# A change to a kernel

A Trainium2 kernel in Tile. Each change is traced through the code before it is run; then its result is given, and at the end why.

## The inputs

From the reference program:

~~~python
D_MODEL = 1024
BATCH = 1
SEQ = 512
DEPTH = 2
CHUNK = 64
NORM_EPS = 1e-6
FFN_HALF = 0.5
D_FF = 2816
A_HEAD_DIM = 64
A_WIDTH = D_MODEL // 2
A_HEADS = A_WIDTH // A_HEAD_DIM
W_LORA = 64
A_LORA = 64
G_LORA = 128
GN_EPS = 64e-5
A_PROJ = 3 * A_WIDTH + W_LORA + A_LORA + G_LORA
A_SPLITS = (A_WIDTH, 2 * A_WIDTH, 3 * A_WIDTH, 3 * A_WIDTH + W_LORA,
            3 * A_WIDTH + W_LORA + A_LORA)
B_WIDTH = D_MODEL // 2
B_BLOCKS = 8
B_BLOCK_DIM = B_WIDTH // B_BLOCKS
CONV_WIDTH = 4
LRU_C = 8.0
IN_PROJ = A_PROJ + 2 * B_WIDTH
C_HEAD_DIM = 64
C_HEADS = D_MODEL // C_HEAD_DIM
C_WIDTH = C_HEADS * C_HEAD_DIM
Q_BLOCK = 128
HEAD_DIM = 64
A_GROUPS = 4
A_WIDTH_2 = A_GROUPS * HEAD_DIM
A_CHUNK = 128
B_HEADS = 4
B_WIDTH_2 = B_HEADS * HEAD_DIM
RET_CHUNK = 128
ROPE_BASE = 10000.0
C_HEADS_2 = 8
C_KV_HEADS = 2
C_WIDTH_2 = C_HEADS_2 * HEAD_DIM
C_KV_WIDTH = C_KV_HEADS * HEAD_DIM
CMP_BLOCK = 32
CMP_STRIDE = 16
SEL_BLOCK = 64
N_SEL = 8
WINDOW = 512
CONV_WIDTH_2 = 3
def setup_inputs(seed=0):
    out = dict(first_inputs(seed))
    for name, value in second_inputs(seed + 1).items():
        if name != "x":
            out[name + "_2"] = value
    return out
def setup_inputs(seed=0):
    import zlib
    import numpy as np
    out = dict(_drawn_inputs(seed))
    spreads = {}
    factors = {'l0_k_k': 3.532, 'l0_gate_a_b': 8.0, 'l0_gate_x_b': 8.0}
    for name, (base, spread) in spreads.items():
        noise = np.random.default_rng([zlib.crc32(name.encode()), seed]).standard_normal(out[name].shape)
        drawn = base * np.exp(spread * noise) if base else spread * noise
        out[name] = __import__('jax').numpy.asarray(drawn.astype(out[name].dtype))
    for name, factor in factors.items():
        out[name] = (out[name] * factor).astype(out[name].dtype)
    return out
~~~

## The kernel

This version passes the check below. Parts that the changes do not touch are left out, as marked.

~~~python
from contextlib import ExitStack
import numpy as np
import concourse.bass as bass
import concourse.tile as tile
from concourse import mybir
from concourse._compat import with_exitstack
F32 = mybir.dt.float32
F32R = mybir.dt.float32r
AF = mybir.ActivationFunctionType
ALU = mybir.AluOpType
ADD, SUB, MUL, MAX, MIN = ALU.add, ALU.subtract, ALU.mult, ALU.max, ALU.min
P = 128
T = 512
D = 1024
DFF = 2816
# ... lines 16 to 20 left out
HALVES = (slice(0, 256), slice(256, 512))
FULL = slice(0, T)
# ... lines 23 to 55 left out
def hybrid_tables():
# ... lines 57 to 69 left out
    dec = [np.where(diff >= 0, np.exp(g * np.maximum(diff, 0)), 0.0) for g in lg]
# ... lines 71 to 75 left out
    tab = np.concatenate([cos, sin] + dec + [zeta] + xi + [perm, neg]
# ... lines 77 to 83 left out
class Net:
# ... lines 85 to 87 left out
        self.psum = ctx.enter_context(tc.tile_pool(name="ps", bufs=8, space=bass.MemoryType.PSUM))
# ... lines 89 to 94 left out
    def A(self, dt=F32):
        return self.pool.tile([P, T], dt, name=self.name("a"), tag="A", bufs=A_BUFS)
# ... lines 97 to 101 left out
    def PS(self):
        return self.psum.tile([P, T], F32, name=self.name("p"), tag="ps", bufs=8)
# ... lines 104 to 108 left out
    def tt(self, out, a, b, op):
        self.nc.vector.tensor_tensor(out, a, b, op=op)
    def stt(self, out, a, s, b, op0, op1):
        self.nc.vector.scalar_tensor_tensor(out, a, s, b, op0=op0, op1=op1)
    def ts(self, out, a, s1, op0, s2=None, op1=None):
        if op1 is None:
            self.nc.vector.tensor_scalar(out, a, s1, None, op0=op0)
        else:
            self.nc.vector.tensor_scalar(out, a, s1, s2, op0=op0, op1=op1)
    def mm(self, out, lhsT, rhs, start=True, stop=True, skip=False):
        self.nc.tensor.matmul(out, lhsT, rhs, start=start, stop=stop, skip_group_check=skip)
    def split(self, src):
        hi, lo = self.A(F32R), self.A(F32R)
        self.nc.scalar.copy(hi, src)
# ... lines 123 to 135 left out
    def load_cols(self, entries):
# ... lines 137 to 150 left out
        total = sum(n for _, n in groups)
        dst = self.pool.tile([P, total], F32, name=self.name("cols"))
        work, base = [], 0
        for parts, n in groups:
# ... lines 155 to 157 left out
            work.append(lambda parts=parts, n=n, base=base: self.fill_cols(dst, parts, n, base))
            base += n
        return work
    def fill_cols(self, dst, parts, n, base):
        st = self.pool.tile([P, P], F32, name=self.name("cst"), tag="cst", bufs=4)
        for name, ap, lo, take, at in parts:
            self.nc.sync.dma_start(st[at:at + take, :], ap[lo:lo + take, :])
        ps = self.PS()
        self.nc.tensor.transpose(ps[:, :n], st[:n, :], self.const("ident")[:n, :n])
        self.nc.vector.tensor_copy(dst[:, base:base + n], ps[:, :n])
        for name, ap, lo, take, at in parts:
            if name.endswith("_post_g") and "ffn" in name:
                g = dst[:, base + at:base + at + take]
                self.ts(g, g, 0.5, MUL)
# ... lines 172 to 174 left out
    def weave(self, *gens):
        todo = [[0.0, i, 1.0 / n, x] for i, (x, n) in enumerate(gens)]
# ... lines 177 to 181 left out
    def wsplit(self, w, k0, nk, segs, rows=None, pairs=False):
        ncols = sum(n for _, n in segs)
# ... lines 184 to 187 left out
        for c0, n in segs:
            if rows is None:
# ... lines 190 to 192 left out
            else:
                for ps, src in rows(w, k0, nk, c0, n):
# ... lines 195 to 197 left out
        if pairs:
            for g in range(2):
                src = raw[:, :m].rearrange("p (k g r d) -> p g k r d", g=2, r=4, d=64)[:, g]
                dst = [z[:, :m].rearrange("p (k r g d) -> p g k r d", g=2, r=4, d=64)[:, g] for z in (hi, lo)]
                self.nc.scalar.copy(dst[0], src)
                self.tt(dst[1], src, dst[0].bitcast(F32), SUB)
        else:
            self.nc.scalar.copy(hi[:, :m], raw[:, :m])
# ... lines 206 to 212 left out
    def chunks(self, w, segs, kt, kc=4, rows=None, pairs=False, start=0):
        for k0 in range(start, kt, kc):
            nk = min(kc, kt - k0)
            parts = [self.wsplit(w, k0, nk, [seg], rows, pairs) for seg in segs]
# ... lines 217 to 219 left out
    def all_chunks(self, *args, **kw):
        return [x for part in self.chunks(*args, **kw) for x in part]
# ... lines 222 to 227 left out
    def gemm_steps(self, w, segs, rhs, kc=4, begun=None, **kw):
        kt = len(rhs)
        psl, k0 = begun or ([None for _, n in segs for _ in range(n // P)], 0)
        for part in self.chunks(w, segs, kt, kc, start=k0, **kw):
            for n in range(len(psl)):
                for k, tiles in part:
                    if k == 0:
                        psl[n] = self.PS()
                    self.three(psl[n], tiles[n], rhs[k], FULL, k == 0, k == kt - 1)
                    yield
        yield psl
    def advance(self, gen, n):
        for _ in range(n):
# ... lines 241 to 243 left out
    def begin(self, w, segs, rhs, out, kc=4, **kw):
        psl = [self.PS() for _, n in segs for _ in range(n // P)]
        out.append((psl, len(rhs)))
        for part in self.chunks(w, segs, len(rhs), kc, **kw):
            for n, ps in enumerate(psl):
                for k, tiles in part:
                    self.three(ps, tiles[n], rhs[k], FULL, k == 0, False)
                yield
    def by_halves(self, w, segs, rhs, **kw):
        kt = len(rhs)
        ws = list(self.all_chunks(w, segs, kt, **kw))
        for sl in HALVES:
            psl = [self.PS() for _ in ws[0][1]]
            for k, tiles in ws:
                for ps, wt in zip(psl, tiles):
                    self.three(ps[:, :256], wt, rhs[k], sl, k == 0, k == kt - 1)
                    yield
            yield sl, psl
    def opening(self, start, rhs):
# ... lines 263 to 265 left out
        psl = [self.PS() for _ in ws[0][1]]
# ... lines 267 to 272 left out
    def gemm_tok(self, w, segs, rhs):
        kt = len(rhs)
        ncols = sum(n for _, n in segs)
        psl = [self.PS() for _ in range(NTT)]
        kc = 1024 // ncols
        for k0 in range(0, kt, kc):
            nk = min(kc, kt - k0)
            hi, lo = self.wsplit(w, k0, nk, segs)
            for j in range(NTT):
                js = slice(j * P, (j + 1) * P)
                for k in range(nk):
                    xh, xl = rhs[k0 + k]
                    first, last = (k0 + k == 0), (k0 + k == kt - 1)
# ... lines 286 to 291 left out
    def tok_pair(self, ws, rhs, jj):
        ps = self.PS()
        for k in range(KD):
            hi, lo = ws[k // 4]
            xh, xl = rhs[k]
            for u in range(2):
                js = slice((2 * jj + u) * P, (2 * jj + u + 1) * P)
                us = slice(u * 256, u * 256 + 256)
# ... lines 300 to 304 left out
    def column_tile(self, w, c0, rhs, every=4):
        ps = self.PS()
        for part in self.chunks(w, [(c0, P)], KD, kc=8):
            for k, (tile_,) in part:
# ... lines 309 to 311 left out
    def token_sums(self, accs, ps):
        n = 0
        for parts in accs:
            for j in range(parts[0].shape[1] // P):
                for i, acc in enumerate(parts):
# ... lines 317 to 323 left out
    def rstd(self, parts, eps, ps):
        ps = self.token_sums([parts], ps)
        v = self.S(4)[:, :ps.shape[1]]
        self.ts(v, ps, eps, ADD)
# ... lines 328 to 336 left out
        ps = ps[:, :dg.shape[1]]
# ... lines 338 to 347 left out
    def load_x(self, x):
        self.x = []
        rows = []
        for j in range(NTT):
# ... lines 352 to 354 left out
            rows.append(h)
        for k in range(KD):
            ps = self.PS()
            for j in range(NTT):
                self.nc.tensor.transpose(ps[:, j * P:(j + 1) * P],
                                         rows[j][k // 4][:, (k % 4) * P:(k % 4 + 1) * P],
                                         self.const("ident"))
            xt = self.A()
            (self.nc.scalar.copy if k % 2 else self.nc.vector.tensor_copy)(xt, ps)
            self.x.append(xt)
    def stats_steps(self):
# ... lines 366 to 368 left out
        ps = self.PS()
        r = self.rstd([acc], 1e-6, ps)
        self.columns = r
        dg = self.diagonal(r)
        yield
        R = self.A()
        self.nc.scalar.copy(R, self.spread(dg, ps))
        yield r, R
    def feed_gain(self, gname):
        def feed(k, sl, hi, lo):
            g = self.col(gname, k)
            self.act(hi[:, sl], self.x[k][:, sl], AF.Identity, scale=g)
            self.stt(lo[:, sl], self.x[k][:, sl], g, hi.bitcast(F32)[:, sl], MUL, SUB)
        return feed
    def feed_mod(self, l, o):
        def feed(k, sl, hi, lo):
            h = self.A()[:, sl]
            self.ts(h, self.x[k][:, sl], self.col(f"mod{l}", o + 8 + k), MUL, self.col(f"mod{l}", o + k), ADD)
            self.nc.scalar.copy(hi[:, sl], h)
            self.tt(lo[:, sl], h, hi.bitcast(F32)[:, sl], SUB)
        return feed
    def feed_all(self, feed):
        rhs = [(self.A(F32R), self.A(F32R)) for _ in range(KD)]
# ... lines 392 to 394 left out
    def postnorm(self, w, rhs, gname, feed, start, rows=None, begun=()):
# ... lines 396 to 398 left out
        for b in range(0, full, 2):
            done = begun[b // 2] if b // 2 < len(begun) else None
            for i, ps in enumerate(self.gemm(w, [(b * P, min(2, full - b) * P)], rhs, rows=rows, begun=done)):
                acc = self.accumulate(acc, ps)
                y = self.A()
                self.ts(y, ps, self.col(gname, b + i), MUL)
                ys.append(y)
        ys += [self.A() for _ in range(nl)]
        nxt = []
        last = self.by_halves(w, [(full * P, nl * P)], rhs, kc=8 // nl, rows=rows)
        first = self.opening(start, nxt)
        def statistics(sl, psl):
            part = acc[:, sl]
            for i, ps in enumerate(psl):
                sq = self.A()[:, sl]
                self.act(sq, ps[:, :256], AF.Square)
                self.tt(sq, part, sq, ADD)
                part = sq
                self.ts(ys[full + i][:, sl], ps[:, :256], self.col(gname, full + i), MUL)
            yield
            dg = self.diagonal(self.rstd([part], 1e-6, psl[0]))
# ... lines 420 to 430 left out
    def tail(self, last, first, statistics, operands):
        def along(work, sl, psl):
            steps = statistics(sl, psl)
            next(steps)
            self.advance(work, 4)
            next(steps)
            self.advance(work, 7)
# ... lines 438 to 442 left out
        R = along(first, sl, psl)
# ... lines 444 to 448 left out
    def hidden(self, w, rhs, psl, evacuate, between=None):
        steps = [(0, 2), (2, 1), (3, 1)] + [(b, 2) for b in range(4, KF, 2)]
        hid, last = [], []
        for b, n in steps:
            if b:
                work = self.gemm_steps(w, [(b * P, n * P), (DFF + b * P, n * P)], rhs, kc=8 // n)
                if b == 3 and between:
                    self.advance(work, 6)
                    next(between)
                    hid += evacuate(*last.pop(0))
                psl = self.complete(work)
# ... lines 460 to 484 left out
    def head_rsqrt(self, sqs, ones, value, op):
        n = len(sqs)
        ps = self.PS()
        for j in range(NTT):
            for p in range(n):
                o = (j * n + p) * 2
                self.mm(ps[:, o:o + 2], sqs[p][:, j * P:(j + 1) * P], self.const(ones))
        v, r = self.S(32), self.S(32)
        self.ts(v[:, :8 * n], ps[:, :8 * n], value, op)
        self.nc.gpsimd.tensor_tensor(r[:, :8 * n], v[:, :8 * n], self.const("mhalf")[:, :8 * n], op=ALU.pow)
        yield
        es = []
        for p in range(n):
            e = self.A()
            self.nc.vector.tensor_copy(
                e.rearrange("p (j h d) -> p j h d", j=NTT, h=2),
                r[:, :8 * n].rearrange("p (j q h) -> p q j h", j=NTT, q=n)[:, p].unsqueeze(3).to_broadcast([P, NTT, 2, 64]))
            es.append(e)
        yield
        out = []
        for p in range(n):
            ps = self.PS()
            for j in range(NTT):
                self.nc.tensor.transpose(ps[:, j * P:(j + 1) * P], es[p][:, j * P:(j + 1) * P], self.const("ident"))
            out.append(ps)
        return out
    def mixer0(self, rhs, psl, feed, start):
        nc, t = self.nc, self.t
        L = "l0_"
        w_in = t[L + "w_in"]
        tab = [self.A() for _ in range(2)]
        for i in range(2):
            nc.sync.dma_start(tab[i], t["rwkv_tab"][:, i * T:(i + 1) * T])
        mask = [tab[i // 8][:, i % 8 * 64:i % 8 * 64 + 64] for i in range(10)]
        strict, eye, level, level0T = mask[0], mask[1], mask[2:8], mask[8]
        incl = tab[1][:, 2 * 64:2 * 64 + P]
        w2a2 = self.A()
        nc.gpsimd.dma_start(w2a2[0:64, :], t[L + "w2"])
        nc.gpsimd.dma_start(w2a2[64:128, :], t[L + "a2"])
        g2 = self.A()
        nc.gpsimd.dma_start(g2, t[L + "g2"])
        onemu = self.pool.tile([P, 14], F32, name="onemu")
        self.ts(onemu, self.col(L + "mu", 0, 14), -1.0, MUL, 1.0, ADD)
        half = self.pool.tile([P, 16], F32, name="halves")
        for i, nm in enumerate(("w0", "a0", "k_a")):
            self.ts(half[:, i * 4:i * 4 + 4], self.col(L + nm, 0, 4), 0.5, MUL)
        self.ts(half[:, 12:], half[:, 8:12], -1.0, MUL, 1.0, ADD)
        hcol = lambda i, p: half[:, i * 4 + p:i * 4 + p + 1]
        c = float(np.exp(-0.5))
        q4 = [slice(i * P, (i + 1) * P) for i in range(4)]
        both = [slice(0, 64), slice(64, 128)]
        v3 = lambda z: z.rearrange("p (c t) -> p c t", t=64)
        over = lambda m, n: m.unsqueeze(1).to_broadcast([P, n, 64])
        reset = self.A()
        nc.gpsimd.tensor_copy(v3(reset), over(mask[9], 8))
        got = {}
        def shift(n, ps):
            p_, o = self.A(), self.A()
            self.tt(p_, ps, R, MUL)
            self.act(o, p_, AF.Identity, scale=onemu[:, n:n + 1])
            self.stt(o[:, 1:], p_[:, :T - 1], self.col(L + "mu", n), o[:, 1:], MUL, ADD)
            got[n] = o
        def project(*tiles):
            for n in tiles:
                for ps in self.column_tile(w_in, n * P, rhs, 2):
                    yield
                shift(n, ps)
                yield
        def exhaust(gen):
            for _ in gen:
                pass
        ahead = [self.column_tile(w_in, n * P, rhs) for n in (0, 8)]
        aps = [next(z) for z in ahead]
        steps = self.stats_steps()
        next(steps)
        next(ahead[0], None)
        _, R = next(steps)
        next(ahead[1], None)
        for n, ps in zip((12, 13, 4, 5), psl):
            shift(n, ps)
        lo, glo = got[12], got[13]
        self.act(lo[0:64, :], lo[0:64, :], AF.Tanh)
        self.act(glo, glo, AF.Tanh, scale=0.5)
        self.ts(glo, glo, 0.5, MUL, 0.5, ADD)
# ... lines 569 to 575 stand in the diff
                nc.tensor.transpose(ps[:, q4[j]], src[:, q4[j]], self.const("ident"))
            o = self.A()
            nc.scalar.copy(o, ps)
            return o
        def quadrants(ps, lhs, rhs_):
            for n in range(8):
                for rows in both:
                    self.mm(ps[rows, n * 64:n * 64 + 64], lhs(rows, n), rhs_(rows, n))
        def cells(tile_):
            return lambda rows, n: tile_[rows, n * 64:n * 64 + 64]
        def token_cells(tile_):
            return lambda rows, n: tile_[rows, n % 4 * P + n // 4 * 64:n % 4 * P + n // 4 * 64 + 64]
        ready = {}
        def prepare(p):
            sl = slice(p * P, (p + 1) * P)
            r, k, v = got.pop(p), got.pop(4 + p), got.pop(8 + p)
            ps = self.PS()
            self.mm(ps, w2a2[0:64, sl], lo[0:64, :])
            cs = self.A()
            self.act(cs, ps, AF.Tanh, bias=hcol(0, p), scale=0.5)
            self.ts(cs, cs, 0.5, MUL, 0.5, ADD)
            ps = self.PS()
            self.mm(ps, w2a2[64:128, sl], lo[64:128, :])
            th = self.A()
            self.act(th, ps, AF.Tanh, bias=hcol(1, p), scale=0.5)
            sq = self.A()
            self.act(sq, k, AF.Square, scale=self.col(L + "k_k", p))
            yield
            rs, = yield from self.head_rsqrt([sq], "blkind", 1e-24, MAX)
            yield
            pr, ip, k_h = self.A(), self.A(), self.A()
            nc.vector.tensor_tensor_scan(pr, reset, cs, 0.0, MUL, ADD)
            self.act(ip, pr, AF.Exp, scale=c)
            self.act(pr, pr, AF.Exp, scale=-c)
            self.ts(k_h, th, hcol(2, p), MUL, hcol(3, p), ADD)
            self.tt(k_h, k_h, k, MUL)
            yield
            self.stt(k, k, self.col(L + "k_k", p), rs, MUL, MUL)
            self.stt(th, th, 1.0, k, ADD, MUL)
            self.stt(th, th, 0.5, ip, MUL, MUL)
            self.tt(ip, k_h, ip, MUL)
            yield
            self.stt(k_h, k_h, self.col(L + "r_k", p), r, MUL, MUL)
            prv = v3(pr)
            self.stt(v3(k)[:, :, 1:], v3(k)[:, :, 1:], -1.0, prv[:, :, :63], MUL, MUL)
            self.ts(v3(k)[:, :, 0:1], v3(k)[:, :, 0:1], -1.0, MUL)
            self.tt(r, r, pr, MUL)
            yield
            ready[p] = k, th, ip, k_h, r, v, pr
        def pair(p):
            at, bt, kt, rk, rt[p], v, pr = ready.pop(p)
            prv = v3(pr)
            W, AK = self.A(), self.A()
            for lt, o in ((bt, W), (kt, AK)):
                for h in range(2):
                    ps = self.PS()
                    for n in range(8):
                        cs_ = slice(n * 64, n * 64 + 64)
                        self.mm(ps[both[n % 2], n // 2 * 64:n // 2 * 64 + 64], lt[both[h], cs_], at[both[h], cs_])
                    self.tt(v3(o[:, h * 256:h * 256 + 256]), v3(ps[:, :256]), over(strict, 4), MUL)
            yield
            X, Z, Q = self.A(), self.A(), self.A()
            wt = []
            for h in range(2):
                wt.append(self.PS())
                for n in range(8):
                    cs_ = slice(n * 64, n * 64 + 64)
                    self.mm(wt[h][both[n % 2], n // 2 * 64:n // 2 * 64 + 64], at[both[h], cs_], bt[both[h], cs_])
            self.tt(v3(Z), v3(W), over(level0T, 8), MUL)
            self.tt(v3(Z), v3(Z), over(eye, 8), ADD)
            for h in range(2):
                self.tt(v3(X[:, h * 256:h * 256 + 256]), v3(wt[h][:, :256]), over(level[0], 4), MUL)
            self.tt(v3(X), v3(X), over(eye, 8), ADD)
            nc.gpsimd.tensor_copy(plall[:, p * 8:p * 8 + 8].unsqueeze(2), prv[:, :, 63:64])
            pl = prv[:, :, 63:64].to_broadcast([P, 8, 64])
            held = {}
            def beside(l):
                if l == 1:
                    held["at"] = tokens(at)
                    v_t[p] = tokens(v)
                elif l in (2, 3):
                    h = l - 2
                    if h == 0:
                        RB[p], held["rk"] = [], []
                    for lt, dst in ((bt, RB[p]), (kt, held["rk"])):
                        ps = self.PS()
                        for j in range(4):
                            self.mm(ps[:, q4[j]], lt[both[h], q4[j]], rt[p][both[h], q4[j]])
                        o = self.A()
                        self.tt(o.rearrange("p (q t) -> p q t", t=P), ps.rearrange("p (q t) -> p q t", t=P),
                                incl.unsqueeze(1).to_broadcast([P, 4, P]), MUL)
                        dst.append(o)
                elif l == 4:
                    ps = self.PS()
                    for j in range(4):
                        for h in range(2):
                            self.mm(ps[both[h], q4[j]], v_t[p][:, j * P + h * 64:j * P + h * 64 + 64],
                                    held["rk"][h][:, q4[j]])
                    Y[p] = self.A()
                    nc.scalar.copy(Y[p], ps)
                    held["rk"] = None
                    ps = self.PS()
                    self.mm(ps, self.const("blk"), rk)
                    self.tt(rk, v, ps, MUL)
                    bonus[p] = rk
# ... lines 681 to 687 stand in the diff
                self.tt(v3(Q), v3(ps), over(level[l], 8), MUL)
                beside(l)
                yield
                if l < 5:
                    ps = self.PS()
                    quadrants(ps, cells(Z), cells(Q))
                    self.tt(X, X, ps, ADD)
                ps = self.PS()
                quadrants(ps, cells(Q), cells(Z))
                self.tt(Z, Z, ps, ADD)
                yield
            ps = self.PS()
            quadrants(ps, cells(AK), token_cells(v_t[p]))
            akv = Q
            nc.scalar.copy(akv, ps)
            GT[p] = self.A()
            for u, rows in enumerate(both):
                ps = self.PS()
                for j in range(4):
                    for h in range(2):
                        self.mm(ps[both[h], j * 64:j * 64 + 64], held["at"][rows, j * P + h * 64:j * P + h * 64 + 64],
                                Z[rows, h * 256 + j * 64:h * 256 + j * 64 + 64])
                nc.scalar.copy(GT[p].rearrange("p (j u t) -> p u j t", u=2, t=64)[:, u], v3(ps[:, :256]))
            yield
            ps = self.PS()
            quadrants(ps, cells(Z), cells(akv))
            H[p] = self.A()
            nc.scalar.copy(H[p], ps)
            yield
        yb, outs, scanned = {}, {}, set()
# ... lines 718 to 752 stand in the diff
        def norm(p):
            assert p in scanned
            d, sq = Y[p], self.A()
            ps = self.PS()
            self.mm(ps, self.const("blk_64"), d)
            self.tt(d, d, ps, SUB)
            self.act(sq, d, AF.Square)
            yield
            rs, = yield from self.head_rsqrt([sq], "blkind_64", 64e-5, ADD)
            yield
            ps = self.PS()
            self.mm(ps, g2[:, p * P:(p + 1) * P], glo)
            self.stt(d, d, self.col(L + "lnx_g", p), rs, MUL, MUL)
            self.stt(d, d, self.col(L + "lnx_b", p), bonus[p], ADD, ADD)
            self.tt(d, d, ps, MUL)
            outs[p] = self.split(d)
            yield
        def chain(*gens):
            for x in gens:
                yield from x
        conv, recurrence, gated = self.rglru(w_in, rhs, R, yb)
        def rows_(w_, k0, nk, c0, n):
            v = w_[(T if k0 < 4 else 0):, :]
            k0 %= 4
            return [(slice(0, P), v[k0 * P:(k0 + nk) * P, c0:c0 + n].rearrange("(k p) c -> p k c", p=P))]
        w_out, begun, mix = t[L + "w_out"], [], []
        def first(b):
            assert len(yb) == 4
            if not mix:
                mix.extend(self.split(yb[i]) for i in range(4))
            while len(mix) - 4 in outs:
                mix.append(outs[len(mix) - 4])
            assert len(begun) == b // 2
            yield from self.begin(w_out, [(b * P, 2 * P)], mix, begun, rows=rows_)
        parts = {"P": (pair, 14), "A": (prepare, 8), "s": (scan, 18), "n": (norm, 6), "c": (conv, KD // 2), "p": (project, KD // 2),
                 "r": (recurrence, 1), "g": (gated, KD // 2), "b": (first, 4)}
        def stream(names):
            for x in names:
                yield from parts[x[0]][0](int(x[1:]))
        for plan in ("A0/p1 p9",
                     "P0*0.88/A1/c0 p6 c1 r0 p2 r1 p10 c2*0.90",
                     "P1/A2*0.99/s0 n0/c3 p7 p3 r2 p11 r3*0.90",
                     "P2/A3*1.12/s1 n1*1.25/g1 g0*0.80",
                     "P3/s2 n2*1.25/g2 g3",
                     "s3 n3*1.10/b0 b2*0.81"):
            streams = [(x + "*1").split("*")[:2] for x in plan.split("/")]
            self.weave(*[(stream(x.split()), float(f) * sum(parts[y[0]][1] for y in x.split())) for x, f in streams])
        mix += [outs[i] for i in range(len(mix) - 4, 4)]
        return self.postnorm(w_out, mix, L + "mix_post_g", feed, start, rows_, begun)
    def rglru(self, w_in, rhs, R, yb):
        nc, t, L = self.nc, self.t, "l0_"
        gates_w = []
        gws = self.pool.tile([P, 1024], F32, name="gws", tag="H", bufs=2)
        nc.gpsimd.memset(gws, 0.0)
        for i, nm in enumerate(("gate_a_w", "gate_x_w")):
            gw = gws[:, i * T:(i + 1) * T]
            gv = gw.rearrange("p (b c) -> p b c", c=P)
            src = t[L + nm].rearrange("(b u) i j -> u i b j", u=2)
            for u in range(2):
                nc.gpsimd.dma_start(gv[u * 64:(u + 1) * 64, :, u * 64:(u + 1) * 64], src[u])
            gates_w.append(gw)
        s8 = self.softplus_neg(self.col(L + "lambda", 0, 4), 8.0)
        n8, gb = self.S(4), self.S(4)
        self.ts(n8, s8, -1.0, MUL)
        self.ts(gb, self.col(L + "gate_x_b", 0, 4), 0.5, MUL)
        hs, conv = {}, {}
        def convolved(p):
            for ps in self.column_tile(w_in, (14 + p) * P, rhs, 2):
                yield
            x_, xc = self.A(), self.A()
            self.tt(x_, ps, R, MUL)
            self.ts(xc, x_, self.col(L + "conv_w", 12 + p), MUL, self.col(L + "conv_b", p), ADD)
            for i in range(3):
                sh = 3 - i
                self.stt(xc[:, sh:], x_[:, :T - sh], self.col(L + "conv_w", 4 * i + p), xc[:, sh:], MUL, ADD)
            conv[p] = x_, xc
            yield
        def recurrence(p):
            x_, xc = conv.pop(p)
            gt = []
            for i, gw in enumerate(gates_w):
# ... lines 834 to 842 left out
            self.stt(u, u, 1.0, xc, ADD, MUL)
# ... lines 844 to 846 left out
            self.stt(th, xc, 1.0, th, ADD, MUL)
            self.act(th, th, AF.Sqrt)
            self.stt(th, th, 0.5, u, MUL, MUL)
# ... lines 850 to 862 left out
    def softplus_neg(self, lam, scale):
        S = lambda: self.S(4)
# ... lines 865 to 867 left out
        self.ts(den, e, 2.0, ADD)
# ... lines 869 to 872 left out
        self.ts(acc, z2, 1.0 / (2 * n + 1), MUL, 1.0 / (2 * n - 1), ADD)
        for j in range(n - 1, 0, -1):
            self.tt(acc, acc, z2, MUL)
            self.ts(acc, acc, 1.0 / (2 * j - 1), ADD)
        self.tt(acc, acc, z, MUL)
        self.ts(mx, lam, -1.0, MUL, 0.0, MAX)
        out = S()
        self.stt(out, acc, 2.0, mx, MUL, ADD)
        self.ts(out, out, scale, MUL)
        return out
    def mixer1(self, rhs, psl, feed, start):
# ... lines 884 to 887 left out
        def query(ps, scale):
            o = self.A()
            self.stt(o, ps, scale, R, MUL, MUL)
            yield
            a, b = self.A(F32R), self.A(F32R)
            nc.scalar.copy(a, o)
            nc.scalar.copy(b[lower], a[lower])
# ... lines 895 to 897 left out
        def key(ps):
# ... lines 899 to 901 left out
            a, b, l0, l1 = (self.A(F32R) for _ in range(4))
            nc.gpsimd.memset(l0[lower].bitcast(F32), 0.0)
            nc.gpsimd.memset(l1[upper].bitcast(F32), 0.0)
            nc.scalar.copy(a, o)
            self.tt(l0[upper], o[upper], a.bitcast(F32)[upper], SUB)
            self.tt(l1[lower], o[lower], a.bitcast(F32)[lower], SUB)
            nc.scalar.copy(b[lower], a[lower])
            nc.vector.tensor_copy(b[upper], a[lower])
            nc.scalar.copy(a[lower], a[upper])
            return a, b, l0, l1
        upper, lower = slice(0, 64), slice(64, 128)
# ... lines 913 to 922 left out
        def values(b, jj, ps):
            o = self.A()
            for u in range(2):
                us = slice(u * 256, u * 256 + 256)
# ... lines 927 to 931 left out
        for part in first:
            next(part)
# ... lines 934 to 937 left out
        _, R = next(steps)
# ... lines 939 to 942 left out
        for p in range(2):
            for _ in opened(p):
                pass
        consts = [self.A(F32R) for _ in range(1)]
        tri, low = consts[0][:, :P], consts[0][:, P:2 * P]
        nc.vector.tensor_copy(consts[0][:, :256], self.consts[:, slice(CONST_OFF["tri"][0], CONST_OFF["tri"][0] + 256)])
        self.tc.keep_in_program_order(nc.scalar.preload_act_table_set("natural_log_exp_and_others"))
        val = lambda p, j, h: v[p // 2, j][:, (p % 2) * P + h * 64:(p % 2) * P + h * 64 + 64]
        more = [["q2", "k2"], [], ["q3", "k3"], ["v1"], ["q4", "w1"], ["k4"], ["v2"], ["w2"], ["q5"], ["k5"],
                ["q6", "v3"], ["k6", "w3"], ["q7"], ["k7"], [], []]
        mix = []
        heads = [(p, h) for p in range(KD) for h in range(2)]
        def work(s):
            return [project(int(n), "qk".index(kind)) if kind in "qk" else products(int(n), "vw".index(kind))
                    for kind, n in (more[s] if s < len(more) else [])]
        before, atts, units, begun = None, [], work(0), []
        for s, (p, h) in enumerate(heads + [(None, None)]):
# ... lines 960 to 975 left out
            for unit in units:
                for _ in unit:
                    pass
            units = work(s + 1)
            for unit in units[:1]:
                next(unit)
            if s == len(heads) - 1:
                for _ in self.begin(t[L + "w_out"], [(0, 2 * P)], mix, begun):
                    pass
            if len(atts) == 2:
# ... lines 986 to 991 left out
                nc.scalar.copy(hi, out)
# ... lines 993 to 997 left out
    def stick(self, q, k, h, masks):
# ... lines 999 to 1002 left out
        ps = [self.PS(), self.PS(), self.PS()]
        z = view(ps)
        for i in (1, 3, 2, 0):
            at = slice(i * P, (i + 1) * P)
# ... lines 1007 to 1010 left out
        sp = [self.A() for _ in range(3)]
        hi, lo = [self.A(F32R) for _ in range(3)], [self.A(F32R) for _ in range(3)]
# ... lines 1013 to 1019 left out
        for x in (1, 2, 0):
            self.stt(sp[x][:, :wid[x]], ps[x][:, :wid[x]], 0.0, es[x], MAX, ADD)
# ... lines 1022 to 1024 left out
        for i in order:
            nc.scalar.copy(h_[i], s_[i])
# ... lines 1027 to 1029 left out
        att = [self.A() for _ in range(3)]
# ... lines 1031 to 1039 left out
    def modulation(self, l):
# ... lines 1041 to 1044 left out
        def piece(b, k):
            if b == 0 and k == 0:
                self.act(cond, self.col("c", 0, 8), AF.Tanh, scale=0.5)
                self.ts(cond, cond, 0.5, MUL, 0.5, ADD)
# ... lines 1049 to 1051 left out
            if k == 0:
                held["acc"] = self.pool.tile([P, 1024], F32, name=self.name("acc"), tag="H", bufs=2)
                self.ts(held["acc"], raw, cond[:, 0:1], MUL)
            else:
                self.stt(held["acc"], raw, cond[:, k:k + 1], held["acc"], MUL, ADD)
            if k == KD - 1:
# ... lines 1058 to 1066 left out
                if b in (1, 4):
                    self.ts(m, m, 1.0, ADD)
# ... lines 1069 to 1079 left out
    def post_ln(self, w, rhs, l, gate, ln, nxt, start, rows=None, begun=()):
# ... lines 1081 to 1085 left out
        def differ():
            ds.append(self.A())
            self.stt(ds[-1], self.x[len(ds) - 1], DN_ALPHA, pivot, MUL, SUB)
        def add(k, ps, sl=FULL):
            d = ds[k][:, sl]
            self.stt(d, ps, self.col(f"mod{l}", gate + k), d, MUL, ADD)
            return d
        def centred(tot):
# ... lines 1094 to 1097 left out
            self.ts(pivot, near, 2.0, MUL)
# ... lines 1099 to 1110 left out
        for b in range(0, full, 2):
            done = begun[b // 2] if b // 2 < len(begun) else None
            work = self.gemm_steps(w, [(b * P, min(2, full - b) * P)], rhs, rows=rows, begun=done)
            if b == 4:
                self.advance(work, 6)
                acc, tot = centred(tot), None
            psl = self.complete(work)
            for i, ps in enumerate(psl):
                if pivot is None:
                    v = self.A()
                    self.ts(v, self.x[b + i], DN_ALPHA, MUL)
# ... lines 1122 to 1127 left out
        for _ in range(nl):
            differ()
        nxt_rhs = []
        last = self.by_halves(w, [(full * P, nl * P)], rhs, kc=8 // nl, rows=rows)
        first = self.opening(start, nxt_rhs)
        def statistics(sl, psl):
            sums, squares = tot[:, sl], acc[:, sl]
            for i, ps in enumerate(psl):
# ... lines 1136 to 1144 left out
            self.stt(m2[:, :2], ps[:, 2:], 1e-5, m2[:, :2], ADD, SUB)
# ... lines 1146 to 1150 left out
        def operands(sl, RM):
            for k in range(KD):
# ... lines 1153 to 1155 left out
                if folded:
# ... lines 1157 to 1162 left out
                    self.ts(h, d, gs, MUL, bs, ADD)
# ... lines 1164 to 1167 left out
    def conv_ffn(self, l, rhs, psl, nxt, start, out=None):
        t = self.t
        def evacuate(b, n, ps):
            out = []
            for i in range(n):
                cv = []
                for u, c in ((ps[i], b + i), (ps[n + i], KF + b + i)):
# ... lines 1175 to 1177 left out
                    self.stt(o[:, 1:], u[:, :T - 1], w(1), o[:, 1:], MUL, ADD)
                    self.stt(o[:, 2:], u[:, :T - 2], w(0), o[:, 2:], MUL, ADD)
# ... lines 1180 to 1188 left out
    def last_ffn(self, l, rhs, psl, evacuate, out):
        nc, t = self.nc, self.t
        w = t["w_down"][l]
        rows = [self.pool.tile([P, 1024], F32, name=self.name("row"), tag="H", bufs=2) for _ in range(2)]
        gate, gain = rows
        bias = [self.A(), self.A()]
        xt = []
        def before():
            nc.gpsimd.dma_start(gain, t["ln2_g"][l:l + 1].to_broadcast([P, D]))
            for i in range(2):
                nc.gpsimd.dma_start(bias[i], t["ln2_b"][l:l + 1, i * T:(i + 1) * T].to_broadcast([P, T]))
                nc.scalar.copy(gate[:, i * T:(i + 1) * T], self.spread(self.diagonal(self.col(f"mod{l}", 40 + 4 * i, 4)), self.PS()))
# ... lines 1201 to 1213 left out
        def weights(k):
# ... lines 1215 to 1217 left out
            nc.scalar.copy(hi, raw)
            self.tt(lo, raw, hi.bitcast(F32), SUB)
            ws[k] = hi, lo
        def product(k, j, i):
            js, cs = slice(j * P, (j + 1) * P), slice(i * T, (i + 1) * T)
# ... lines 1223 to 1249 left out
        for j in range(NTT):
# ... lines 1251 to 1257 left out
            self.ts(v, mv[:, 1:2], 1e-5, ADD)
            nc.gpsimd.tensor_tensor(r, v, self.const("mhalf")[:, :1], op=ALU.pow)
            for i in range(2):
                self.stt(ds[i], ds[i], mv[:, 0:1], gain[:, i * T:(i + 1) * T], SUB, MUL)
            for i in range(2):
                self.stt(ds[i], ds[i], r, bias[i], MUL, ADD)
                nc.sync.dma_start(out[j * P:(j + 1) * P, i * T:(i + 1) * T], ds[i])
    def hybrid(self, l, rhs, first, nxt, start):
        nc, t = self.nc, self.t
        w = t["w_in2"][l]
        tab = [self.A() for _ in range(5)]
        for i in range(5):
            nc.sync.dma_start(tab[i], t["hybrid_tab"][:, i * T:(i + 1) * T])
        q4 = [slice(i * P, (i + 1) * P) for i in range(4)]
        v4 = lambda z: z.rearrange("p (q t) -> p q t", t=P)
        group = [slice(0, 64), slice(64, 128)]
        w1 = []
        for nm in "kv":
            w1.append([self.A().rearrange("p (j e) -> p j e", e=64) for _ in range(2)])
# ... lines 1277 to 1285 left out
        for i, nm in enumerate(("a_ln_g", "a_ln_b")):
# ... lines 1287 to 1295 left out
        for ps in first:
            q.append([self.A(F32R), self.A(F32R)])
            for g in range(2):
                self.act(q[-1][g][group[g]], ps[group[g]], AF.Identity, scale=0.125)
                self.stt(q[-1][g][group[1 - g]], ps[group[g]], 0.125, q[-1][g].bitcast(F32)[group[g]], MUL, SUB)
# ... lines 1301 to 1306 left out
        def keys(c0):
            for ps in self.column_tile(w, c0, rhs):
                pass
            kk.append([self.A(F32R) for _ in range(4)])
# ... lines 1311 to 1327 left out
        both, vals, gt = [self.A(), self.A()], [], self.pool.tile([P, 96], F32, name=self.name("g"), tag="gates", bufs=1)
        def others_of_nsa():
            keys(2560)
            yield
            for j, ps in enumerate(self.gemm_tok(w, [(2432, 128), (2688, 152)], rhs)):
                o = both[j // 2][:, j % 2 * 256:j % 2 * 256 + 256]
                nc.scalar.copy(o, ps[:, :256])
                vals.append((o[:, :P], o[:, P:]))
                self.act(gt[:, j * 24:j * 24 + 24], ps[:, 256:280], AF.Tanh, scale=0.5)
            self.ts(gt, gt, 0.5, MUL, 0.5, ADD)
# ... lines 1338 to 1342 left out
        def rows(w_, k0, nk, c0, n):
            if k0 == 0:
                return [(slice(0, P), w_[0:nk * P, c0:c0 + n].rearrange("(k p) c -> p k c", p=P))]
            v = w_[T:2 * T, c0:c0 + n].rearrange("(g r d) c -> g d r c", g=2, r=4)
            return [(slice(g * 64, g * 64 + 64), v[g]) for g in range(2)]
        rest, begun = others(), []
        def late():
            for _ in rest:
                pass
            yield from self.begin(t["w_out2"][l], [(0, 2 * P)], mix, begun, rows=rows)
        y = self.nsa(q, kk, vals, gt, kc, vz, tab, others_of_nsa(), rest, late())
        return self.post_ln(t["w_out2"][l], mix + y, l, 16, "ln1", nxt, start, rows, begun)
    def gating(self, us, vg, ln, ws, bs, mix):
        nc = self.nc
        ps = self.PS()
# ... lines 1358 to 1360 left out
        nc.scalar.copy(wst, ps)
# ... lines 1362 to 1366 left out
        for j in range(NTT):
            v3 = lambda z: z.rearrange("p (g d) -> p g d", d=64)
# ... lines 1369 to 1372 left out
            nc.vector.tensor_reduce(m, v3(vg[j]), axis=mybir.AxisListType.X, op=ADD)
            self.ts(m, m, 1.0 / 64, MUL)
            self.tt(v3(o), v3(vg[j]), b3(m), SUB)
            self.act(sq, o, AF.Square)
            nc.vector.tensor_reduce(q, v3(sq), axis=mybir.AxisListType.X, op=ADD)
            self.ts(q, q, 1.0 / 64, MUL, 1e-5, ADD)
            nc.gpsimd.tensor_tensor(r, q, self.const("mhalf")[:, :4], op=ALU.pow)
            self.tt(v3(o), v3(o), b3(r), MUL)
# ... lines 1381 to 1399 left out
        self.act(a, ps, AF.Identity, scale=scale)
# ... lines 1401 to 1407 left out
    def retention(self, l, w, rhs, tab, mix):
        nc = self.nc
        q4 = [slice(i * P, (i + 1) * P) for i in range(4)]
        v4 = lambda z: z.rearrange("p (q t) -> p q t", t=P)
        bc4 = lambda m: m.unsqueeze(1).to_broadcast([P, 4, P])
        dec = tab[2]
# ... lines 1414 to 1422 left out
        for jj in range(2):
# ... lines 1424 to 1426 left out
            nc.scalar.copy(o, ps)
# ... lines 1428 to 1431 left out
        for p in range(2):
# ... lines 1433 to 1436 left out
            for j in range(NTT):
                nc.tensor.transpose(ps[:, q4[j]], k[:, q4[j]], self.const("ident"))
            kt = self.A()
            nc.scalar.copy(kt, ps)
            sc = []
            for h in range(2):
                hs = slice(h * 64, h * 64 + 64)
                ps = self.PS()
                for j in range(NTT):
                    self.mm(ps[:, q4[j]], k[hs, q4[j]], q[hs, q4[j]])
                o = self.A()
                self.tt(v4(o), v4(ps), bc4(dec[:, q4[2 * p + h]]), MUL)
# ... lines 1449 to 1451 left out
            for j in range(NTT - 1):
                vz = self.A()
                self.tt(vz[:, :P], vr[j][:, p * P:(p + 1) * P], zeta[:, p * P:(p + 1) * P], MUL)
                for h in range(2):
                    hs = slice(h * 64, h * 64 + 64)
                    self.mm(kv[hs, j * 64:j * 64 + 64], kt[:, j * P + h * 64:j * P + h * 64 + 64],
# ... lines 1458 to 1460 left out
            for j in range(1, NTT - 1):
                for h in range(2):
                    hs = slice(h * 64, h * 64 + 64)
                    self.stt(st[hs, j * 64:j * 64 + 64], st[hs, j * 64 - 64:j * 64], CHUNK_DECAY[2 * p + h],
# ... lines 1465 to 1470 left out
            self.stt(g_, th, 1.0, ps, ADD, MUL)
            sg.append(g_)
            ps = self.PS()
            for j in range(NTT):
                for h in range(2):
                    hs = slice(h * 64, h * 64 + 64)
                    self.mm(ps[hs, q4[j]], vr[j][:, p * P + h * 64:p * P + h * 64 + 64], sc[h][:, q4[j]],
                            j == 0, False)
                    if j:
                        self.mm(ps[hs, q4[j]], st[hs, j * 64 - 64:j * 64], qx[hs, q4[j]], False, j == NTT - 1)
# ... lines 1481 to 1495 left out
        for p in range(2):
            o = ds[p]
            self.stt(o, o, self.col(f"b_gn_g{l}", p), rs[p], MUL, MUL)
            self.ts(o, o, self.col(f"b_gn_b{l}", p), ADD, 0.5, MUL)
# ... lines 1500 to 1502 left out
    def shifted_pairs(self, ps):
        st = self.pool.tile([P, 1024], F32, name=self.name("st"), tag="H", bufs=2).rearrange("p (g t) -> p g t", g=2)
        for g in range(2):
            gs = slice(g * 64, g * 64 + 64)
            self.nc.vector.tensor_copy(st[0:64, g, :], ps[gs, :])
            self.nc.scalar.copy(st[64:128, g, :T - 1], ps[gs, 1:])
        return st
    def position_parts(self, l, w1):
        pb = self.A()
        for i, nm in enumerate("kv"):
# ... lines 1513 to 1527 left out
        ps = self.PS()
# ... lines 1529 to 1536 left out
    def compressed_heads(self, hid, w2, kc):
        nc = self.nc
        ps = self.PS()
        vz, pv = self.A(), self.PS()
        nc.gpsimd.memset(vz, 0.0)
        for g in range(2):
            cs = slice(g * 31, g * 31 + 31)
# ... lines 1544 to 1548 left out
        for r in range(4):
            rs = slice(r * 32, r * 32 + 31)
# ... lines 1551 to 1555 left out
    def doubled(self, ps, *parts):
        halves = [slice(0, 64), slice(64, 128)]
        for g in range(2):
            hi, low = parts[g], parts[2 + g]
            self.nc.gpsimd.memset(low[halves[1 - g]].bitcast(F32), 0.0)
            for half in (halves[g], halves[1 - g]):
                self.nc.scalar.copy(hi[half], ps[halves[g]])
            self.tt(low[halves[g]], ps[halves[g]], hi.bitcast(F32)[halves[g]], SUB)
    def nsa(self, q, kk, vals, gt, kc, vz, tab, ready, rest, late):
        nc = self.nc
        X = mybir.AxisListType.X
        q4 = [slice(i * P, (i + 1) * P) for i in range(4)]
        group = [slice(0, 64), slice(64, 128)]
# ... lines 1569 to 1571 left out
        def scores(i, b, g):
# ... lines 1573 to 1575 left out
            for r0 in range(0, 4, per):
                ps = self.PS()
                for u in range(per):
                    o = u * n
                    self.products(ps[:, o:o + n], q[r0 + u][g], kk[b], g, q4[i], slice(0, n), u == 0, False)
# ... lines 1581 to 1596 left out
        def weights(i, b, g, sm, probs):
            nc.vector.reciprocal(sm, sm)
            self.tt(sm, sm, gates[i][:, 1 + b, g * 4:g * 4 + 4], MUL)
            for r in range(4):
                if r % 2:
                    self.ts(probs[r], probs[r], sm[:, r:r + 1], MUL)
# ... lines 1603 to 1605 left out
        def values(i, b, probs, out):
            for kt in range(i + 1):
                pts = []
                for g in range(2):
                    ps = self.PS()
                    for r in range(4):
                        nc.tensor.transpose(ps[:, q4[r]], probs[g][r][:, q4[kt]], self.const("ident"))
                    pts.append(self.A())
                    (nc.vector.tensor_copy if g else nc.scalar.copy)(pts[g], ps)
                for g in range(2):
                    self.mm(out[group[g], :], vals[kt][b][:, group[g]], pts[g], b == 0 and kt == 0, False, True)
                yield
        def blocks(i):
# ... lines 1619 to 1622 left out
            for g in range(2):
                ps = self.PS()
                for r in range(4):
                    self.products(ps[:, r * 32:r * 32 + 32], q[r][g], kc, g, q4[i], slice(0, 32), True, True)
# ... lines 1627 to 1636 left out
        def finish(i, pr, out):
# ... lines 1638 to 1642 left out
            for r in range(4):
                for g in range(2):
                    self.mm(out[group[g], q4[r]], vz[:, g * 256 + r * 64:g * 256 + r * 64 + 64],
                            pt[:, g * P:g * P + P], False, r == 3, True)
            if not y:
                for _ in range(2):
                    z = self.pool.tile([P, 1024], F32R, name=self.name("y"), tag="H", bufs=2)
                    y.append((z[:, :T], z[:, T:]))
                y.extend((self.A(F32R), self.A(F32R)) for _ in range(2))
            for r in range(4):
                hi, lo = y[r][0][:, q4[i]], y[r][1][:, q4[i]]
                nc.scalar.copy(hi, out[:, q4[r]])
                self.tt(lo, out[:, q4[r]], hi.bitcast(F32), SUB)
        steps = [(3, 0), (0, 0), (3, 1), (1, 0), (0, 1), (2, 0), (2, 1), (1, 1)]
        before, out, cmp_ = None, {}, {}
        cnt = iter("0200112003110110200111000110020301001101")
        def fill():
            for _ in range(int(next(cnt, 0))):
                next(rest, None)
        first = True
        for step in steps + [None]:
            work = iter(())
# ... lines 1665 to 1667 left out
            if before:
# ... lines 1669 to 1671 left out
                work = values(i, b, probs, out[i])
                for _ in range((i + 2) // 2):
                    next(work)
# ... lines 1675 to 1685 left out
            for _ in work:
# ... lines 1687 to 1703 left out
        for _ in late:
# ... lines 1705 to 1782 left out
~~~

## The check

Each version is built for the chip and then run in the instruction-level simulator with its race detector on. The run must end, and the outputs must be finite and agree with the reference within bounds. A version can fail by a data race, a semaphore race, a deadlock, NaN or inf, wrong values, a read of memory that it has not written, or a refusal by the build. The simulator fills memory that was never written with NaN and refuses most reads of bytes that still belong to an earlier tile. Tile gives a tile its slot at its first write; tiles of one tag take their slots in the order in which the code first writes them, while other ready work may be reordered; a deadlock over slots is found when the kernel is built.

## Change 1, to the kernel above

~~~diff
--- before.py
+++ after.py
@@ -569,7 +569,7 @@
         for n, ps in zip((0, 8), aps):
             shift(n, ps)
         plall = self.S(32)
-        rt, bonus, GT, H, RB, Y, bh_t, kh_t, v_t = ([None] * 4 for _ in range(9))
+        rt, bonus, GT, H, RB, Y, bh_t, KV, v_t = ([None] * 4 for _ in range(9))
         def tokens(src):
             ps = self.PS()
             for j in range(NTT):
@@ -681,7 +681,15 @@
                 else:
                     nc.gpsimd.tensor_tensor(v3(bt), v3(bt), pl, op=MUL)
                     nc.gpsimd.tensor_tensor(v3(kt), v3(kt), pl, op=MUL)
-                    bh_t[p], kh_t[p] = tokens(bt), tokens(kt)
+                    bh_t[p] = tokens(bt)
+                    kh_t, KV[p] = tokens(kt), self.A()
+                    for u, rows in enumerate(both):
+                        ps = self.PS()
+                        for j in range(4):
+                            for h in range(2):
+                                at_ = slice(j * P + h * 64, j * P + h * 64 + 64)
+                                self.mm(ps[both[h], j * 64:j * 64 + 64], kh_t[rows, at_], v_t[p][rows, at_])
+                        nc.scalar.copy(KV[p].rearrange("p (j u t) -> p u j t", u=2, t=64)[:, u], v3(ps[:, :256]))
             for l in range(1, 6):
                 ps = self.PS()
                 quadrants(ps, cells(W), cells(X))
@@ -718,35 +726,34 @@
         def scan(p):
             both_, py = self.pool.tile([P, 1024], F32, name=self.name("sc"), tag="H", bufs=2), self.PS()
             work, U = both_[:, :T], both_[:, T:]
-            part = lambda i: work[:, i * P:i * P + P]
-            nc.gpsimd.memset(work, 0.0)
+            part = lambda i: work[:, i * 64:i * 64 + 64]
+            nc.gpsimd.memset(part(0), 0.0)
             yield
             state = part(0)
             for ch in range(8):
                 j, o = ch // 2, (ch % 2) * 64
                 rows, cs_ = slice(o, o + 64), slice(ch * 64, ch * 64 + 64)
-                tk = lambda h: slice(j * P + h * 64, j * P + h * 64 + 64)
-                u = U[:, j * P:j * P + P]
-                ps = self.PS()
-                self.mm(ps[rows, :P], GT[p][:, cs_], state)
-                self.tt(u[rows, :].rearrange("t (h v) -> t h v", h=2), ps[rows, :P].rearrange("t (h v) -> t h v", h=2),
-                        H[p].rearrange("t (h j v) -> t h j v", h=2, j=4)[rows, :, j, :], ADD)
+                ps = [self.PS(), self.PS()]
+                for h in range(2):
+                    self.mm(ps[h][rows, :64], GT[p][both[h], cs_], state[both[h], :])
+                for h in range(2):
+                    self.tt(U[rows, j * P + h * 64:j * P + h * 64 + 64], ps[h][rows, :64],
+                            H[p][rows, h * 256 + j * 64:h * 256 + j * 64 + 64], ADD)
                 dec = part(2)
-                self.ts(dec, state, plall[:, p * 8 + ch:p * 8 + ch + 1], MUL)
-                pss = self.PS()
+                self.stt(dec, state, plall[:, p * 8 + ch:p * 8 + ch + 1], KV[p][:, cs_], MUL, ADD)
                 for h in range(2):
-                    self.mm(pss[both[h], both[h]], kh_t[p][rows, tk(h)], v_t[p][rows, tk(h)], True, False)
-                self.mm(py[:, cs_], state, rt[p][:, cs_], ch == 0, False, True)
+                    self.mm(py[both[h], cs_], state[both[h], :], rt[p][both[h], cs_], ch == 0, False, True)
                 yield
                 for h in range(2):
-                    self.mm(pss[both[h], both[h]], bh_t[p][rows, tk(h)], u[rows, both[h]], False, True)
+                    at_ = slice(j * P + h * 64, j * P + h * 64 + 64)
+                    self.mm(ps[0][both[h], 64:128], bh_t[p][rows, at_], U[rows, at_])
                 state = part(1 - ch % 2)
+                self.tt(state, dec, ps[0][:, 64:128], ADD)
+                yield
+            for j in range(4):
                 for h in range(2):
-                    self.tt(state[both[h], both[h]], dec[both[h], both[h]], pss[both[h], both[h]], ADD)
-                if ch % 2:
-                    for h in range(2):
-                        self.mm(py[both[h], q4[j]], u[:, both[h]], RB[p][h][:, q4[j]], False, True, True)
-                yield
+                    self.mm(py[both[h], q4[j]], U[:, j * P + h * 64:j * P + h * 64 + 64], RB[p][h][:, q4[j]],
+                            False, True, True)
             self.tt(Y[p], Y[p], py, ADD)
             scanned.add(p)
             yield
~~~

### Trace

1. Diff order.
 - List names: `kh_t` leaves the nine lists and `KV` enters.
 - `beside(5)`: `kh_t` becomes local. `KV[p]` is one new A tile, filled from two PSUM tiles (one per u) by ScalarE copies.
 - `scan`: `part` narrows from 128 to 64 columns and the memset covers `part(0)` only. The state is now head-stacked [128, 64]. `ps` is a list of two PSUM tiles and `pss` is gone.
 - `dec` becomes one `stt` that adds KV. The py products are split by head. The bh product lands in `ps[0][:, 64:128]`. The RB products move behind the chunk loop.

2. Names. In `beside`, `kh_t`, `ps`, `rows`, `u`, `h` and `at_` are locals of the nested function. `pair` consumes its own `ps` in `self.tt(v3(Q), v3(ps), ...)` before `beside(l)`. The only old readers of `kh_t[p]` in print were in `scan`, and they are replaced. `v_t[p]` is set at l == 1, before l == 5. No name is left without a writer.

3. KV values. `tokens(kt)` puts token-in-128 on partitions and channel at `j*P + h*64`. For u=0, j=0, h=0, lhsT is `kh_t[0:64, 0:64]` and rhs is `v_t[0:64, 0:64]`. K is 64 tokens, and the output [k, v] lands at `ps[0:64, 0:64]`. For u=1, j=3, h=1, rows 64:128 and columns 448:512 give `ps[64:128, 192:256]`. The copy writes KV column j*128 + u*64 + v, which is chunk 2j+u times 64. Both u passes cover all 512 columns. `scan` reads `KV[p][:, cs_]` with cs_ = ch*64, so chunk 7 reads 448:512 (j=3, u=1). The layout agrees, and kt was already multiplied by pl before `tokens(kt)`, as for the old product.

4. Do the KV products collide in PSUM? Each u has its own `self.PS()`, so one bank sees one row tile. The two heads lie in different column tiles, and start=True clears bits but not data. The ScalarE copy reads after the data dependency on all eight products. Closed by `ps = self.PS()` inside the u loop.

5. Scan, ch=0. `part(0)` is zero on all 128 partitions. `ps[0][0:64, :64]` gets `GT[0:64, 0:64]`ᵀ times `state[0:64]`; `ps[1]` gets the same from partitions 64:128. GT was built with head h on partitions both[h] and column ch*64+t, so the contraction runs over that head's keys. The old block-diagonal state gave the same sums, since its other blocks were zero. U takes H at `h*256 + j*64`. `quadrants` with `token_cells` puts n = h*4 + j there, so that agrees.

6. `dec` is part(2), columns 128:192, equal to (state * pl) + KV. The `stt` argument order (a, s, b, MUL, ADD) gives exactly that. All SBUF operands start at partition 0, and plall is a [P,1] scalar. After the yield, bhᵀU for both heads fills `ps[0]` columns 64:128 on all 128 partitions, and `state = part(1)` gets dec plus that. Old recurrence: pl*state + khᵀv + bhᵀu. New: the same sum in another association. At ch=1 state is part(1), rows are 64:128, and the next state is part(0). At ch=7 the last write is part(0). Nothing reads columns 192 and up of `work`, so the narrower memset leaves no unwritten read.

7. `ps[0]` is written by two row tiles. At ch=1, `ps[0][64:128, :64]` comes from row tile 0, then row tile 64 writes `ps[0][both[h], 64:128]`. These are the same bank and quadrant, which the PSUM page of the Trainium skill names as a collision if simultaneous. Are they ordered? The h=0 bh product reads `U[rows, at_]`, which VectorE wrote after reading `ps[0]`, which needed the first product complete. The h=1 product follows with the same row tile. The VectorE read of `ps[0]` is also past by then, and the U write for h=1 reads `ps[1]`, another bank. The dependency through U closes it. The two GT products have different row tiles but separate banks.

8. py flags. At ch=0 the h=0 product has start=True and clears quadrants 0 and 1; h=1 clears quadrants 2 and 3. Neither clears the other's bits. For ch=1..7 start is False and the columns' bits are clear, so the data overwrite. The eight late RB products then find bits set and add. Each covers `py[both[h], q4[j]]`, j = 0..3, exactly once.

9. py row tiles. h=0 is row tile 0 into partitions 0:64, and h=1 is row tile 64 into 64:128, one bank and perhaps concurrent. The vendor's wording forbids different row tiles in one bank at once; the skill's measured collision is bank × quadrant, and these quadrants are disjoint. `quadrants` has the same shape in the checked version, with rows choosing both input and output partitions. The RB products use K=128, which takes in both row groups of the array, so they cannot run beside a K=64 product that occupies one of them; the page also has matmuls start and complete in order. This is the least comfortable spot, and it is not a finding.

10. RB values. `U[:, j*P+h*64 ...]` has K=128 tokens, all written by ch=2j and 2j+1. The moved loop reads U once every part is complete. U is never overwritten between chunks, since each chunk has its own rows and columns, so delaying the products changes no value. RB[p] tiles were already alive until the last j.

11. SBUF slots. At the first write of `kh_t`, bt is dead while kt and bh_t are live. At the first write of KV, kt and pr have had their last reads, so bh_t, kh_t and KV replace kt, bh_t and kh_t. The live count does not rise at the new allocation. Afterwards kh_t dies, KV takes its long life, and v_t[p] is released after the `akv` product instead of in `scan`. A_BUFS is not printed, but the count is no higher than in the passing order.

12. PSUM slots. Old chunk: ps, pss, py. New chunk: ps[0], ps[1], py, with ps[0] crossing the yield as pss did. In the last plan b0 and b2 hold four, so 4 + 3 = 7 of 8, and ps[1] is released by its U add. The KV tiles are each copied at once. Other streams' single tiles can wait for those releases, as none of the releases needs a later PSUM tile of another stream.

13. Yields in `scan`: 1 + 8*2 + 1 = 18, matching `(scan, 18)`. `pair` gains none. `assert p in scanned` and `len(yb) == 4` see the same interleaving.

14. Operand rules. The U and state adds each take one PSUM input, and GpSimd touches only SBUF. Start partitions are 0 or 64, and every matmul here is fp32 with N at most 128. All are legal.

15. Weighing. No fault emerged. The riskiest new access is the second use of `ps[0]` by another row tile, closed by the read of `U[rows, at_]`. The per-head py writes come next, kept apart by `both[h]` on the output. The forecast is a pass, with what doubt remains on row-tile handling in one bank and the unseen slot total.

Verdict before the run: it passes the check (chance of passing: 88 in 100).

### Result

The version passed the check. It also gave the right result on a Trainium2 chip.

## Why change 1 passed

A near version failed with a data race:

~~~text
PsumBankConflict: PSUM bank conflict (core 0): PE WRITE(p664_4033) and the earlier PE WRITE(p664_4033) both use PSUM bank 4, partitions 0-31, and nothing orders them: the earlier instruction is PE instruction #2508 and engine PE is only synchronized with PE instructions through #2507. PSUM collision: two Tensor Engine matmuls from different row tiles (stationary operands at SBUF partitions 0 and 64, tiling mode 64x64) write the same PSUM bank quadrant (partitions 0-63 and 0-63) without ordering. The PE array runs different row tiles of one tiling mode concurrently; on trn2 this is NRT error 1004 (PSUM_COLLISION) at 4 or more fp32 columns per matmul and silently wrong sums at 1-2 columns.
[cut]
~~~

From that version to this one:

~~~diff
--- before.py
+++ after.py
@@ -683,12 +683,12 @@
                     nc.gpsimd.tensor_tensor(v3(kt), v3(kt), pl, op=MUL)
                     bh_t[p] = tokens(bt)
-                    kh_t, ps = tokens(kt), self.PS()
-                    for ch in range(8):
-                        rows = both[ch % 2]
-                        for h in range(2):
-                            at_ = slice(ch // 2 * P + h * 64, ch // 2 * P + h * 64 + 64)
-                            self.mm(ps[both[h], ch * 64:ch * 64 + 64], kh_t[rows, at_], v_t[p][rows, at_])
-                    KV[p] = self.A()
-                    nc.scalar.copy(KV[p], ps)
+                    kh_t, KV[p] = tokens(kt), self.A()
+                    for u, rows in enumerate(both):
+                        ps = self.PS()
+                        for j in range(4):
+                            for h in range(2):
+                                at_ = slice(j * P + h * 64, j * P + h * 64 + 64)
+                                self.mm(ps[both[h], j * 64:j * 64 + 64], kh_t[rows, at_], v_t[p][rows, at_])
+                        nc.scalar.copy(KV[p].rearrange("p (j u t) -> p u j t", u=2, t=64)[:, u], v3(ps[:, :256]))
             for l in range(1, 6):
                 ps = self.PS()
@@ -734,10 +734,10 @@
                 j, o = ch // 2, (ch % 2) * 64
                 rows, cs_ = slice(o, o + 64), slice(ch * 64, ch * 64 + 64)
-                u = U[:, j * P:j * P + P]
-                ps = self.PS()
+                ps = [self.PS(), self.PS()]
                 for h in range(2):
-                    self.mm(ps[rows, both[h]], GT[p][both[h], cs_], state[both[h], :])
-                self.tt(u[rows, :].rearrange("t (h v) -> t h v", h=2), ps[rows, :P].rearrange("t (h v) -> t h v", h=2),
-                        H[p].rearrange("t (h j v) -> t h j v", h=2, j=4)[rows, :, j, :], ADD)
+                    self.mm(ps[h][rows, :64], GT[p][both[h], cs_], state[both[h], :])
+                for h in range(2):
+                    self.tt(U[rows, j * P + h * 64:j * P + h * 64 + 64], ps[h][rows, :64],
+                            H[p][rows, h * 256 + j * 64:h * 256 + j * 64 + 64], ADD)
                 dec = part(2)
                 self.stt(dec, state, plall[:, p * 8 + ch:p * 8 + ch + 1], KV[p][:, cs_], MUL, ADD)
@@ -745,14 +745,14 @@
                     self.mm(py[both[h], cs_], state[both[h], :], rt[p][both[h], cs_], ch == 0, False, True)
                 yield
-                pss = self.PS()
                 for h in range(2):
-                    tk = slice(j * P + h * 64, j * P + h * 64 + 64)
-                    self.mm(pss[both[h], :64], bh_t[p][rows, tk], u[rows, both[h]])
+                    at_ = slice(j * P + h * 64, j * P + h * 64 + 64)
+                    self.mm(ps[0][both[h], 64:128], bh_t[p][rows, at_], U[rows, at_])
                 state = part(1 - ch % 2)
-                self.tt(state, dec, pss[:, :64], ADD)
-                to = slice(j * P + o, j * P + P)
+                self.tt(state, dec, ps[0][:, 64:128], ADD)
+                yield
+            for j in range(4):
                 for h in range(2):
-                    self.mm(py[both[h], to], u[rows, both[h]], RB[p][h][rows, to], False, ch % 2 == 1, True)
-                yield
+                    self.mm(py[both[h], q4[j]], U[:, j * P + h * 64:j * P + h * 64 + 64], RB[p][h][:, q4[j]],
+                            False, True, True)
             self.tt(Y[p], Y[p], py, ADD)
             scanned.add(p)
~~~

Row tiles sharing a PSUM bank are the weak point. The near version's message states the rule: two matmuls of one tiling mode from stationary operands at SBUF partitions 0 and 64, writing one bank quadrant without ordering, collide. The skill's PSUM page agrees.

The near version did this in several places. Its KV products filled one `ps` with `rows = both[ch % 2]`, so both row tiles wrote `ps[both[h], ...]`. Its scan wrote `ps[rows, both[h]]` from `GT[p][both[h], cs_]`, two row tiles into the same 64 partitions. Its RB products used `u[rows, both[h]]` with K=64 into `py`, where `state[both[h], :]` also writes. The message names one tile, `p664_4033`, but no source line. The KV tile is likely, since `beside` runs before that pair's scan, but the scan's `ps` also fits partitions 0-63.

The passing version takes `ps = self.PS()` inside `for u, rows in enumerate(both)`, so each KV bank sees one row tile. `ps = [self.PS(), self.PS()]` gives each head's GT product a bank. The reuse `ps[0][both[h], 64:128]` reads `U[rows, at_]`, which VectorE wrote only after reading the GT product, so that product has finished. State products write disjoint quadrants of `py`, and the late RB products use all 128 rows, so they are not row tiles of the 64x64 mode.

The trace in hindsight. The forecast was right. Steps 4, 7 and 9 decided it: one bank per u, the wait through `U[rows, at_]`, and disjoint quadrants for the state products in `py`. Step 11 has one slip. It counts `kt` as live at the first write of `kh_t`, but `tokens` issues its transposes, the last reads of `kt`, before the copy into its output tile. At that point only `bh_t` and `kh_t` remain of that set, so `KV` does add one tile for a moment compared with the old order. That makes three, no more than `bt`, `kt` and `pr` at the start of `beside(5)`. The other steps hold. The recounts hold: 1 + 8*2 + 1 = 18 yields, 4 + 3 = 7 PSUM tiles, and KV columns 448:512 for j=3, u=1.

Step 9's claim that K=128 products "cannot run beside" a K=64 product was inferred. Both the simulator and the chip run accepted the sequence, though one good chip run does not prove that reason. Step 11 rested on the unprinted `A_BUFS` and step 12 on the other streams' waits not ending in a deadlock; the successful build settles both for this schedule.

To carry over. When a change splits K=128 matmuls into K=64 products by head or chunk, list for each PSUM bank quadrant the start partitions of the stationary operands writing it. Where both 0 and 64 occur in one tiling mode, require separate banks or quadrants, or a data dependency, wait or explicit drain that completes one product before the other.
